# A change to a kernel

A Trainium2 kernel in Tile for eight cores. Each change is traced through the code before it is run; then its result is given, and at the end why.

## The inputs

From the reference program:

~~~python
D_MODEL = 1024
BATCH = 1
SEQ = 512
DEPTH = 2
GRID_W = 64
CTX_LEN = 256
Q_BLOCK = 128
ROPE_BASE = 10000.0
EPS = 1e-6
A_HEADS = 4
A_HD = 64
A_VD = 2 * A_HD
B_HEADS = 8
B_NOPE = 64
B_ROPE = 32
B_QK = B_NOPE + B_ROPE
B_VD = 64
B_QLORA = 384
B_KVLORA = 256
POOL_WINDOWS = (2, 4, 8, 16)
POOL_GROUP = 128
C_WIDTH = len(POOL_WINDOWS) * POOL_GROUP
D_WIDTH = 512
N_BRANCH = 4
BRANCH_W = 512
D_FF = 4 * D_MODEL
IN_SIZES = (2 * A_HEADS * A_HD, 2 * A_HEADS * A_HD, A_HEADS * A_VD,
            B_QLORA, B_KVLORA, B_ROPE,
            C_WIDTH,
            D_WIDTH, D_WIDTH, D_WIDTH,
            N_BRANCH * D_MODEL)
D_IN = sum(IN_SIZES)
kernel_name = 'hybrid_parallel_gated_diffusion_block'
_drawn_inputs = setup_float32
def setup_float32(seed: int = 0) -> dict:
    key = jax.random.key(0)
    ks = jax.random.split(key, 26)
    f32 = jnp.float32
    def nrm(k, shape, scale):
        return jax.random.normal(k, shape, f32) * scale
    def gain(k, shape, noise=0.05):
        return 1.0 + nrm(k, shape, noise)
    return {
        'x': nrm(ks[0], (BATCH, SEQ, D_MODEL), 1.0),
        'c': nrm(ks[1], (BATCH, D_MODEL), 1.0),
        'ctx': nrm(ks[2], (BATCH, CTX_LEN, D_MODEL), 1.0),
        'c_ctx': nrm(ks[3], (D_MODEL,), 1.0),
        'w_mod': nrm(ks[4], (DEPTH, D_MODEL, 6 * D_MODEL), D_MODEL ** -0.5),
        'b_mod': nrm(ks[5], (DEPTH, 6 * D_MODEL), 0.02),
        'g_norm1': gain(ks[6], (DEPTH, D_MODEL)),
        'g_norm2': gain(ks[7], (DEPTH, D_MODEL)),
        'w_in': nrm(ks[8], (DEPTH, D_MODEL, D_IN), D_MODEL ** -0.5),
        'gq_a': gain(ks[9], (DEPTH, A_HD)),
        'gk_a': gain(ks[10], (DEPTH, A_HD)),
        'lam_a': nrm(ks[11], (DEPTH, 4, A_HD), 0.1),
        'g_sub_a': gain(ks[12], (DEPTH, A_VD)),
        'g_cq': gain(ks[13], (DEPTH, B_QLORA)),
        'w_uq': nrm(ks[14], (DEPTH, B_QLORA, B_HEADS * B_QK), B_QLORA ** -0.5),
        'g_ckv': gain(ks[15], (DEPTH, B_KVLORA)),
        'w_ukv': nrm(ks[16], (DEPTH, B_KVLORA, B_HEADS * (B_NOPE + B_VD)), B_KVLORA ** -0.5),
        'gq_b': gain(ks[17], (DEPTH, B_QK)),
        'gk_b': gain(ks[18], (DEPTH, B_QK)),
        'w_pool': nrm(ks[19], (DEPTH, len(POOL_WINDOWS), POOL_GROUP, POOL_GROUP), POOL_GROUP ** -0.5),
        's_pool': gain(ks[20], (DEPTH, C_WIDTH), 0.1),
        'w_conv': nrm(ks[21], (DEPTH, 3, D_WIDTH), 3 ** -0.5),
        'w_branch': nrm(ks[22], (DEPTH, N_BRANCH, BRANCH_W, D_MODEL), BRANCH_W ** -0.5),
        'w_o': nrm(ks[23], (DEPTH, D_MODEL, D_MODEL), D_MODEL ** -0.5),
        'w_ff1': nrm(ks[24], (DEPTH, D_MODEL, D_FF), D_MODEL ** -0.5),
        'w_ff2': nrm(ks[25], (DEPTH, D_FF, D_MODEL), D_FF ** -0.5),
    }
def setup_float32(seed=0):
    import zlib
    import numpy as np
    out = dict(_drawn_inputs(seed))
    spreads = {}
    factors = {'gq_a': 8.0,
     'gk_a': 8.0,
     'lam_a': 3.855,
     'g_sub_a': 4.611,
     'g_cq': 8.0,
     'g_ckv': 8.0,
     'gq_b': 8.0,
     'gk_b': 8.0}
    for name, (base, spread) in spreads.items():
        noise = np.random.default_rng([zlib.crc32(name.encode()), seed]).standard_normal(out[name].shape)
        drawn = base * np.exp(spread * noise) if base else spread * noise
        out[name] = jnp.asarray(drawn.astype(out[name].dtype))
    for name, factor in factors.items():
        out[name] = (out[name] * factor).astype(out[name].dtype)
    return out
def setup_inputs():
    return {k: jnp.asarray(v).astype(jnp.bfloat16) for k, v in setup_float32(0).items()}
~~~

## The kernel

This version passes the check below. Parts that the changes do not touch are left out, as marked.

~~~python
import math
import numpy as np
import concourse.bass as bass
from concourse import mybir
from concourse.kernels.custom_comms import mesh
F32 = mybir.dt.float32
F16 = mybir.dt.float16
BF16 = mybir.dt.bfloat16
ACT = mybir.ActivationFunctionType
ALU = mybir.AluOpType
AX = mybir.AxisListType
G8 = [list(range(8))]
# ... lines 13 to 70 left out
def kernel(tc, ins, outs):
    nc = tc.nc
    V, S, P, T = nc.vector, nc.scalar, nc.gpsimd, nc.tensor
# ... lines 74 to 79 left out
    with contextlib.ExitStack() as st:
        st.enter_context(tc.manual_schedule(engines={mybir.EngineType.SP, mybir.EngineType.Pool}))
        cp = st.enter_context(tc.sbuf_pool(name="const", bufs=1))
# ... lines 83 to 85 left out
        sm = st.enter_context(tc.sbuf_pool(name="small", bufs=3))
# ... lines 87 to 90 left out
        def big(which=None):
            if which is None:
                which = order[0][turn[0] % len(order[0])]
                turn[0] += 1
            return pb.tile([128, 1024], F32, tag="p" + which, name="big")
        def tpt():
            return pt.tile([128, 1024], F16, tag="tp", name="tp")
        def tps():
            return pt.tile([128, 512], F32, tag="tp", name="tps")
        def keep_warm(n, tag):
            pw = big(tag)
            for _ in range(n):
                T.matmul(pw[:, 0:512].rearrange("p (a b) -> p a b", a=4), lhsT=ones[:], rhs=ones[:].unsqueeze(1).to_broadcast([128, 4, 128]), start=True, stop=True)
        def kp(a):
            return a.rearrange("(k p) n -> p k n", p=128)
        def load_mod(l, W, eng, dep=None):
            hs = []
            wmd = kp(ins["w_mod"][l])
            for i, tag in enumerate(("e1a", "e1b")):
                wm = ap.tile([128, 4, 768], BF16, tag=tag, name="wmod")
                if dep is not None and i == 0:
                    P.tensor_copy(wm[0:1, 0, 0:1], dep)
                for k in range(0, 4, 2):
                    eng.dma_start(out=wm[:, k:k + 2], in_=wmd[:, 4 * i + k:4 * i + k + 2])
                hs.append(wm)
# ... lines 116 to 126 left out
        def load_qkv(l, W, eng, a, b, step=4):
            src = kp(ins["w_in"][l])
            for k in range(0, 8, step):
                eng.dma_start(out=W["qkv"][:, k:k + step, a:b], in_=src[:, k:k + step, a:b])
# ... lines 131 to 143 left out
        def load_u(l, W, eng, dep=None):
            wu = ap.tile([128, 4352], BF16, tag="R8", name="wu")
            if dep is not None:
                P.tensor_copy(wu[0:1, 0:1], dep)
            wuq = wu[:, 0:2304].rearrange("p (k n) -> p k n", k=3)
            wukv = wu[:, 2304:4352].rearrange("p (k n) -> p k n", k=2)
# ... lines 150 to 159 stand in the diff
            for i, off in enumerate((O_PC, O_PX, O_PB) if part == 1 else ()):
                eng.dma_start(out=w2[:, :, 128 + 64 * i:192 + 64 * i], in_=src[:, :, bass.ds(pid * 64 + off, 64)])
            for n in ((2, 3, 0, 1) if part == 2 else ()):
                eng.dma_start(out=w2[:, :, 320 + 128 * n:448 + 128 * n], in_=src[:, :, bass.ds(pid * 128 + (O_G + 1024 * n), 128)])
        def load_p2_small(l, W):
            wpl = ap.tile([128, 64], BF16, tag="wpool", name="wpool")
            nc.sync.dma_start(out=wpl[:], in_=ins["w_pool"][l, 0])
            W["pool"] = wpl
            spl = ap.tile([64, 1], BF16, tag="spool", name="spool")
            nc.sync.dma_start(out=spl[:], in_=ins["s_pool"][l, bass.ds(pid * 64, 64)].unsqueeze(1), allow_slow_non_contiguous=True)
            W["spool"] = spl
            wcv = ap.tile([128, 3], BF16, tag="wconv", name="wconv")
            nc.sync.dma_start(out=wcv[64:128, :], in_=ins["w_conv"][l].rearrange("a c -> c a"), allow_slow_non_contiguous=True)
            W["conv"] = wcv
        def load_br(l, W, eng):
            wbr = ins["w_branch"][l]
            wbA = ap.tile([128, 4, 128], BF16, tag="wbA", name="wbA")
            eng.dma_start(out=wbA[:], in_=wbr[0].rearrange("(k p) d -> p k d", p=128))
            wbB = ap.tile([128, 4, 128], BF16, tag="wbB", name="wbB")
            eng.dma_start(out=wbB[:], in_=wbr[1].rearrange("(k p) d -> p k d", p=128))
            wbC = ap.tile([128, 8, 128], BF16, tag="wbC", name="wbC")
            eng.dma_start(out=wbC[0:64], in_=wbr[2].rearrange("(k p) d -> p k d", p=64))
            eng.dma_start(out=wbC[64:128], in_=wbr[3].rearrange("(k p) d -> p k d", p=64))
            W["bA"], W["bB"], W["bC"] = wbA, wbB, wbC
        def load_wo(l, W, eng):
            wo = ap.tile([128, 8, 1024], BF16, tag="R16", name="wo")
            for k in range(0, 8, 2):
                eng.dma_start(out=wo[:, k:k + 2], in_=kp(ins["w_o"][l])[:, k:k + 2])
            W["o"] = wo
        def load_f1(l, W, eng):
            w1 = ap.tile([128, 8, 512], BF16, tag="R13", name="wf1")
            for k in range(0, 8, 4):
                eng.dma_start(out=w1[:, k:k + 4], in_=kp(ins["w_ff1"][l])[:, k:k + 4])
            W["f1"] = w1
        def load_f2(l, W, eng, dep):
            wf2 = ap.tile([128, 4, 1024], BF16, tag="R8", name="wf2")
            P.tensor_copy(wf2[0:1, 0, 0:1], dep)
            for k in range(0, 4, 2):
                eng.dma_start(out=wf2[:, k:k + 2], in_=kp(ins["w_ff2"][l])[:, k:k + 2])
            W["f2"] = wf2
        W, Wn = {}, {}
        cc = cp.tile([128, 2, 8], BF16, name="cc")
        nc.sync.dma_start(out=cc[:, 0, :], in_=ins["c"][0].rearrange("(k p) -> p k", p=128), allow_slow_non_contiguous=True)
        nc.sync.dma_start(out=cc[:, 1, :], in_=ins["c_ctx"][:].rearrange("(k p) -> p k", p=128), allow_slow_non_contiguous=True)
        x0 = cp.tile([96, 1024], BF16, name="x0")
# ... lines 205 to 208 left out
        ident = cp.tile([128, 128], F16, name="ident")
        nc.sync.dma_start(out=ident[:], in_=id_d[:, :])
        new_qkv(W)
        src0 = kp(ins["w_in"][0])
# ... lines 213 to 218 stand in the diff
        cth = cp.tile([128, 2, 8], F32, name="cth")
        S.activation(cth[:], cc[:], ACT.Exp, scale=-1.0)
        csl = cp.tile([128, 2, 8], F32, name="csl")
        V.tensor_scalar(cth[:], cth[:], 1.0, None, ALU.add)
# ... lines 223 to 227 left out
        def rstd_act(out, src, parts, g, scale, mid=None):
            lnv = sm.tile([128, 32], F32, tag="rs_l", name="rs_l")
            S.activation(lnv[0:parts, 0:g], src, ACT.Ln, scale=scale, bias=eps[0:parts])
            S.activation(out, lnv[0:parts, 0:g], ACT.Exp, scale=-0.5)
        def mods_own(W):
# ... lines 233 to 237 left out
            mown = sm.tile([128, 6, 2], F32, tag="mown", name="mown")
            msum = sm.tile([128, 6, 2], F32, tag="msum", name="msum")
            pvv = ps[:, 0:24].rearrange("p (i b h) -> p i b h", i=6, b=2)
            V.tensor_copy(mown[:], pvv[:, :, :, 0])
            V.tensor_tensor(msum[:], mown[:], pvv[:, :, :, 1], ALU.add)
            V.tensor_tensor(mown[:], msum[:], W["bmod"][:].unsqueeze(2).to_broadcast([128, 6, 2]), ALU.add)
            return mown
        def mods_gather(l, W, mown):
# ... lines 246 to 249 left out
            for z, i in ((0, 1), (1, 4)):
                tmp = sm.tile([128, 8, 2], F32, tag="ab_t", name="ab_t")
                V.tensor_scalar(tmp[:], mv[:, i], 1.0, None, ALU.add)
                V.tensor_tensor(AB[:, z], tmp[:], W["gn"][:, z, :].unsqueeze(2).to_broadcast([128, 8, 2]), ALU.mult)
            return mv, AB
        def gt_rep(mv, z):
            i = (2, 5)[z]
            rep = t1_.tile([128, 8, 96], F16, tag="xn", name="mrep")
            sc = (0.5, 1.0)[z]
            P.tensor_scalar(rep[:, :, 0:64], mv[:, i, :, 0:1].to_broadcast([128, 8, 64]), sc, None, ALU.mult)
            P.tensor_scalar(rep[:, :, 64:96], mv[:, i, :, 1:2].to_broadcast([128, 8, 32]), sc, None, ALU.mult)
            return rep
        def gt_mm(rep, z, gt, tag):
            pg = big(tag)
            for k in range(8):
                T.matmul(pg[0:96, k * 128:(k + 1) * 128], lhsT=rep[:, k, :], rhs=ident[:], start=True, stop=True)
            S.copy(gt[:, z, 0:512], pg[0:96, 0:512])
            V.tensor_copy(gt[:, z, 512:1024], pg[0:96, 512:1024])
        def row_rstd(xh, nt):
            scr = t1_.tile([96, 1024], F16, tag="xn", name="sqscr")
            ss = sm.tile([128, 3], F32, tag="ss1", name="ss1")
# ... lines 271 to 310 left out
        def gate_load(dst, dep):
            P.tensor_copy(dst, dep)
        gate_load(W["qkv"][0:1, 4, 1536:1537], mods[0][1][0:1, 0, 0, 0:1])
        nc.sync.dma_start(out=W["qkv"][:, 4:8, 1536:2208], in_=src0[:, 4:8, 1536:2208])
        load_qkv(0, W, nc.sync, 0, 1024, 2)
        rope = cp.tile([96, 192], F32, name="rope")
# ... lines 317 to 319 left out
        for l in range(2):
# ... lines 321 to 323 left out
            NT = 768 if L0 else 512
# ... lines 325 to 330 left out
            hg = ap.tile([128, 8, 8 * nt], F16, tag="R16", name="hg")
            hLo = hx = None
            if L0:
# ... lines 334 to 339 left out
                ph = big("C")
# ... lines 341 to 344 left out
                for k0 in (0, 4):
                    ks = slice(k0, k0 + 4)
                    t = tp_.tile([128, 4, 96], F32, tag="h0_t", name="h0_t")
                    for a, b, c in ((0, 64, 0), (64, 96, 1)):
                        n = b - a
                        V.tensor_tensor(t[:, :, a:b], pv[:, ks, a:b], AB[:, 0, ks, c:c + 1].to_broadcast([128, 4, n]), ALU.mult)
                        V.tensor_tensor(t[:, :, a:b], t[:, :, a:b], mv[:, 0, ks, c:c + 1].to_broadcast([128, 4, n]), ALU.add)
                    S.copy(hT[:, ks, :], t[:])
                    (P if k0 == 0 else V).tensor_tensor(hLo[:, ks, :], t[:], hT[:, ks, :], ALU.subtract)
                mesh.tile_mesh_allgather_device(tc, hg[:], hT[:].rearrange("p k c -> p (k c)"), "R p f -> S p R f", replica_groups=G8)
                load_p2(0, W, nc.sync, 0)
                load_qkv(0, W, nc.sync, 1024, 1536, 4)
                load_u(0, W, nc.sync)
                load_p2(0, W, nc.sync, 1)
                load_p2(0, W, nc.sync, 2)
                load_p2_small(0, W)
                load_br(0, W, nc.sync)
                band = ap.tile([128, 5, 128], F16, tag="band", name="band")
                nc.sync.dma_start(out=band[:], in_=band_d[bass.ds(pid, 1)].rearrange("a p j t -> (a p) j t"))
            else:
# ... lines 365 to 378 stand in the diff
            P.tensor_tensor(S2[:, :, 32:64], rope[:, 96:128].unsqueeze(1).to_broadcast([96, 2, 32]), gb2[:, :, 0:32], ALU.mult)
            CB = ap.tile([96, 2, 32], F32, tag="CB", name="CB")
            SB = ap.tile([96, 2, 32], F32, tag="SB", name="SB")
            for z, o in ((0, 192), (1, 288)):
                P.tensor_tensor(CB[:, z], rope[:, 128:160], gb[:, o:o + 32], ALU.mult)
                P.tensor_tensor(SB[:, z, 0:16], rope[:, 160:176], gb[:, o + 16:o + 32], ALU.mult)
                P.tensor_tensor(SB[:, z, 16:32], rope[:, 176:192], gb[:, o:o + 16], ALU.mult)
            gnp = ap.tile([96, 64], F32, tag="gnp", name="gnp")
            P.tensor_tensor(gnp[:], gb[:, 128:192], gb[:, 224:288], ALU.mult)
            lp = ap.tile([128, 2, 64], F32, tag="lamp", name="lamp")
            ltv = W["lam"][:].rearrange("p (a b) -> p a b", a=4)
            P.tensor_tensor(lp[:], ltv[:, 0:4:2, :], ltv[:, 1:4:2, :], ALU.mult)
            ls = sm.tile([128, 2], F32, tag="lams", name="lams")
            V.reduce_sum(ls[:], lp[:], AX.X)
            le = sm.tile([128, 2], F32, tag="lame", name="lame")
            S.activation(le[:], ls[:], ACT.Exp)
            nlam = sm.tile([128, 1], F32, tag="nlam", name="nlam")
            V.tensor_tensor(nlam[:], le[:, 1:2], le[:, 0:1], ALU.subtract)
# ... lines 397 to 402 stand in the diff
                n = b - a
                for k in range(8):
                    T.matmul(ps[0:96, 0:n], lhsT=hT[:, k, :], rhs=wq[:, k, a:b], start=(k == 0), stop=(k == 7 and not lo))
# ... lines 406 to 408 left out
            def colproj(ps, c0, c1, po=0, ks=range(8)):
                m = c1 - c0
                for k in ks:
                    T.matmul(ps[po:po + m, 0:512], lhsT=w2[:, k, c0:c1], rhs=hgv[:, :, k, 0:64], start=(k == 0), stop=(k == 7))
                    if L0:
                        T.matmul(ps[po:po + m, 512:768], lhsT=w2[:, k, c0:c1], rhs=hgv[:, :, k, 64:96], start=(k == 0), stop=(k == 7))
# ... lines 415 to 418 left out
                QA, KA, EA = 0, 32, 128
                QB, KB, EB = 0, 64, 256
            exsA = ap.tile([128, 8, EA], F16, tag="e1a", name="exsA")
# ... lines 422 to 429 stand in the diff
                own_proj(p1[:, 512:1024], O_CKV, O_CKV + 288, L0)
                p2 = big("B")
                own_proj(p2[:, 0:512], O_KA, O_KA + 512, L0)
                own_proj(p2[:, 512:1024], O_QA, O_QA + 512, L0)
                sqt = ap.tile([96, 1024], F32, tag="t6", name="sqt")
                ss3 = sm.tile([96, 3], F32, tag="ss3", name="ss3")
                for j, (a, b) in enumerate(((0, 384), (512, 768), (768, 800))):
                    S.activation(sqt[:, a:b], p1[0:96, a:b], ACT.Square, scale=(b - a) ** -0.5, accum_out=ss3[:, j:j + 1])
                rs3 = sm.tile([96, 3], F32, tag="rs3", name="rs3")
                rstd_act(rs3[:], ss3[:], 96, 3, 1.0)
                lat16 = ap.tile([96, nhl, 640], F16, tag="mprod", name="lat16")
                if L0:
                    latn = ap.tile([96, 640], F32, tag="qBg", name="latn")
                    for (a, b, o, j) in ((0, 384, 0, 0), (512, 768, 384, 1)):
                        V.scalar_tensor_tensor(latn[:, o:o + b - a], p1[0:96, a:b], rs3[:, j:j + 1], gb[:, 320 + o:320 + o + b - a], ALU.mult, ALU.mult)
                        S.copy(lat16[:, 0, o:o + b - a], latn[:, o:o + b - a])
# ... lines 446 to 450 left out
                kr = sm.tile([96, 3, 32], F32, tag="kr", name="kr")
# ... lines 452 to 454 left out
                krt = sm.tile([96, 2, 32], F16, tag="krt", name="krt")
                P.tensor_tensor(kr[:, 2], kr[:, 0], kr[:, 1], ALU.add)
                P.tensor_copy(krt[:, 0], kr[:, 2])
                if L0:
                    P.tensor_tensor(krt[:, 1], kr[:, 2], krt[:, 0], ALU.subtract)
                for z in range(nhl):
                    P.tensor_copy(kB[:, :, z, 64:96], krt[:, z:z + 1, :].to_broadcast([96, 8, 32]))
                uc = ap.tile([128, 774], F32, tag="uc", name="uc")
                P.memset(uc[64:128, :], 0.0)
# ... lines 464 to 467 left out
                        j = z * 5 + i
                        T.transpose(tl[:, j * 96:(j + 1) * 96], lat16[:, z, i * 128:(i + 1) * 128], ident96)
                S.copy(latT[:], tl[:, 0:5 * nhl * 96].rearrange("p (j c) -> p j c", c=96))
# ... lines 471 to 480 stand in the diff
                V.tensor_tensor(v1, p2v, C2[:].unsqueeze(2).to_broadcast([96, 2, 8, 64]), ALU.mult)
                V.tensor_tensor(v2[:, :, :, 0:32], p2v[:, :, :, 32:64], S2[:, :, 0:32].unsqueeze(2).to_broadcast([96, 2, 8, 32]), ALU.mult)
                V.tensor_tensor(v2[:, :, :, 32:64], p2v[:, :, :, 0:32], S2[:, :, 32:64].unsqueeze(2).to_broadcast([96, 2, 8, 32]), ALU.mult)
# ... lines 484 to 486 left out
                pq = big("A")
# ... lines 488 to 492 left out
                S.copy(vsv[:, :, 0, 0:128], pv3)
                P.tensor_copy(vsv[:, :, 1, 0:128], vsv[:, :, 0, 0:128])
                pk = big("B")
# ... lines 496 to 501 left out
                pu = big("C")
                colproj(pu, 0, 128)
                rsb = rsA16[:].unsqueeze(2).to_broadcast([96, 16, 64])
                w1_ = tt1.rearrange("p (g d) -> p g d", d=64)
                w2_ = tt2.rearrange("p (g d) -> p g d", d=64)
                V.tensor_tensor(tt1, tt1, tt2, ALU.add)
                kqA = ap.tile([96, 2048 if L0 else 1024], F16, tag="x1", name="kqA")
                if L0:
# ... lines 510 to 513 left out
                    S.copy(kA[:, :, 0], kv_)
                    S.copy(qA[:, :, 0], w2_[:, 8:16])
# ... lines 516 to 521 left out
                ssB = sm.tile([96, 24], F32, tag="ssB", name="ssB")
# ... lines 523 to 529 left out
                u16 = ap.tile([128, NT], F16, tag="yB", name="u16")
                S.copy(u16[:], pu[:, 0:NT])
                S.copy(vsv[:, :, 0, 128:256], pk[0:96, 512:1024].rearrange("p (h d) -> p h d", d=128))
                P.tensor_copy(vsv[:, :, 1, 128:256], vsv[:, :, 0, 128:256])
                rsB = sm.tile([96, 24], F32, tag="rsB", name="rsB")
                lnB = sm.tile([96, 24], F32, tag="lnB", name="lnB")
                def rstdB():
                    S.activation(lnB[:, 0:16], ssB[:, 0:16], ACT.Ln, scale=1.0 / 64, bias=eps[0:96])
                    S.activation(lnB[:, 16:24], ssB[:, 16:24], ACT.Ln, scale=1.0 / 32, bias=eps[0:96])
                    S.activation(rsB[:], lnB[:], ACT.Exp, scale=-0.5)
# ... lines 540 to 542 left out
                for hp in range(2):
# ... lines 544 to 553 left out
                    for hh in range(2):
# ... lines 555 to 558 left out
                        else:
                            S.copy(dst, sr)
# ... lines 561 to 563 left out
                if L0:
# ... lines 565 to 567 left out
                    for m in range(2):
                        qd = exsA[:, :, QA + 48 * m:QA + 48 * m + 48].rearrange("p (h s) c -> p h s c", s=2)
                        S.copy(qd[:, :, :, 0:32], tqv[:, :, m, 0:64].rearrange("p h (s c) -> p h s c", s=2))
                        S.copy(qd[:, :, :, 32:48], tqv[:, :, m, 64:96].rearrange("p h (s c) -> p h s c", s=2))
# ... lines 572 to 578 left out
                vd = ap.tile([128, 6, 256], F16, tag="vd", name="vd")
                mesh.tile_mesh_alltoall_device(tc, vd[:], vs[:], "R (t p) S f -> S (R p) t f", sizes={"p": 16, "t": 6}, replica_groups=G8)
                pc_ = big("C")
                colproj(pc_, 128, 256)
# ... lines 583 to 588 stand in the diff
                r1 = tt2[:, 0:256].rearrange("p (h d) -> p h d", d=32)
                r2 = tt2[:, 256:512].rearrange("p (h d) -> p h d", d=32)
                for half in range(2):
# ... lines 592 to 595 left out
                    if L0:
                        S.copy(qB[:, hs, 0, 0:64], b1[:, hs])
# ... lines 598 to 601 left out
                S.copy(pcs[64:128, 0:NT], pc_[0:64, 0:NT])
# ... lines 603 to 605 left out
                pbp = big("A")
                colproj(pbp, 256, 320, 64)
                segs = [(0, 512, 1)] + ([(512, 768, 515)] if L0 else [])
                if L0:
                    V.tensor_tensor(b2, b2, gnb, ALU.mult)
                    S.copy(kB[:, :, 0, 0:64], b2)
                    V.tensor_tensor(r1, r1, r2, ALU.add)
                    V.tensor_tensor(r2, r1, rrb, ALU.mult)
                    V.tensor_tensor(kB[:, :, 1, 0:64], b2, kB[:, :, 0, 0:64], ALU.subtract)
                    S.copy(qB[:, :, 0, 64:96], r2)
                else:
                    V.tensor_tensor(kB[:, :, 0, 0:64], b2, gnb, ALU.mult)
                    V.tensor_tensor(r1, r1, r2, ALU.add)
                    V.tensor_tensor(qB[:, :, 0, 64:96], r1, rrb, ALU.mult)
                for a, b, o in segs:
                    V.tensor_tensor(uc[64:128, o:o + b - a], pcs[64:128, a:b], pc_[64:128, a:b], ALU.mult)
# ... lines 622 to 625 left out
                S.copy(d16[:], pd[:, 0:ntile * 64].rearrange("p (t c) -> p t c", c=64))
                S.preload_act_table_set("exp_and_others")
                qb = 48 if L0 else 32
                for hp in range(2):
# ... lines 630 to 635 left out
                    cpy = V.tensor_copy if hp else S.copy
                    cpy(dst[:, :, 0], src)
                    cpy(dst[:, :, 1], src)
                th = ap.tile([128, 4, NT], F16, tag="t6", name="th")
                def gate(n, tag, ks=range(8)):
                    pg = big(tag)
                    colproj(pg, 320 + 128 * n, 448 + 128 * n, 0, ks)
                    rest = range(ks[-1] + 1, 8)
                    return (lambda: colproj(pg, 320 + 128 * n, 448 + 128 * n, 0, rest)) if len(rest) else None, lambda: S.activation(th[:, n, :], pg[:, 0:NT], ACT.Tanh, scale=0.5)
                g2b, g2 = gate(2, "C", range(4))
                for hp in range(2):
# ... lines 647 to 651 left out
                    for s_ in range(2):
                        cpy = V.tensor_copy if hp else S.copy
# ... lines 654 to 656 left out
                exB = ap.tile([96, 8, EB], F16, tag="e2b", name="exB")
# ... lines 658 to 660 left out
                py = big("B")
# ... lines 662 to 671 left out
                _, g3 = gate(3, "C")
                ycp = ap.tile([128, NT], F16, tag="ycp", name="ycp")
                spf = sm.tile([64, 1], F32, tag="spf", name="spf")
                V.tensor_copy(spf[:], W["spool"][:])
                S.activation(ycp[0:64, :], py[0:64, 0:NT], ACT.Copy, scale=spf[:])
                g3()
                wcf = sm.tile([128, 3], F32, tag="wcf", name="wcf")
                V.tensor_copy(wcf[64:128], W["conv"][64:128])
                cacc = ap.tile([128, 768], F32, tag="mprod", name="cacc")
                cac2 = ap.tile([128, 768], F32, tag="macc", name="cac2")
                for a, b, o in segs:
                    n = b - a
                    V.tensor_scalar(cacc[64:128, a:b], uc[64:128, o:o + n], wcf[64:128, 1:2], None, ALU.mult)
                    V.scalar_tensor_tensor(cac2[64:128, a:b], uc[64:128, o - 1:o - 1 + n], wcf[64:128, 0:1], cacc[64:128, a:b], ALU.mult, ALU.add)
                    V.scalar_tensor_tensor(cacc[64:128, a:b], uc[64:128, o + 1:o + 1 + n], wcf[64:128, 2:3], cac2[64:128, a:b], ALU.mult, ALU.add)
                V.tensor_tensor(ycp[64:128, :], cacc[64:128, 0:NT], pbp[64:128, 0:NT], ALU.mult)
                nA = 384 if L0 else 256
                yg = ap.tile([128, 8 * (NT + 2 * nA)], F16, tag="R34", name="yg")
# ... lines 690 to 696 stand in the diff
                qBg = ap.tile([96, 2, nhl, nA], F16, tag="qBg", name="qBg")
                qAg = ap.tile([128, nhl, nA], F16, tag="qAg", name="qAg")
                for m in range(nhl):
                    cpy = P.tensor_copy if m else V.tensor_copy
# ... lines 701 to 703 left out
                for hh in range(2):
                    cpy = P.tensor_copy if hh else V.tensor_copy
# ... lines 706 to 713 left out
                def merge(n, first, last, tag):
                    box = {}
                    mms = []
                    for a, b, ta, tb_ in msx:
                        if n < 2:
                            ygn, wbn = (ygA, W["bA"]) if n == 0 else (ygB, W["bB"])
                            for h in range(4):
                                if a == 0:
                                    rhs = ygn[:, 2 * h:2 * h + 2, 0:256].rearrange("p s (r i) -> p r s i", i=32)
                                else:
                                    rhs = ygn[:, 2 * h:2 * h + 2, 256:384].rearrange("p s (r i) -> p r s i", i=16)
                                mms.append((a, b, wbn[:, h, :], rhs, h == 0, h == 3))
                        else:
                            rows = slice(0, 64) if n == 2 else slice(64, 128)
                            for r in range(8):
                                mms.append((a, b, W["bC"][rows, r, :], ygc[rows, r, a:b], r == 0, r == 7))
                    def mm(part):
                        if "pp" not in box:
                            box["pp"] = big(tag)
                        for a, b, w, rhs, st_, sp_ in part:
                            T.matmul(box["pp"][:, a:b], lhsT=w, rhs=rhs, start=st_, stop=sp_)
                    def tail():
                        pp = box["pp"]
                        if first:
# ... lines 738 to 744 stand in the diff
                        for a, b, ta, tb_ in msx:
                            w = tb_ - ta
                            V.tensor_tensor(ms[:, :, ta:tb_], macc[:, a:b].rearrange("p (r i) -> p r i", i=w), mprod[:, a:b].rearrange("p (r i) -> p r i", i=w), ALU.add)
                    tail.is_tail = True
                    return [(lambda part=mms[i:i + 4]: mm(part)) for i in range(0, len(mms), 4)] + [tail]
                def max_exp(ps, nk, scale, pout):
                    mx = sm.tile([128, 1], F32, tag="mx", name="mx")
                    V.reduce_max(mx[:], ps[:, 0:nk], AX.X)
                    nb = sm.tile([128, 1], F32, tag="nb", name="nb")
                    V.tensor_scalar(nb[:], mx[:], -scale, None, ALU.mult)
                    sden = sm.tile([128, 1], F32, tag="sden", name="sden")
                    S.activation(pout[:, 0:nk], ps[:, 0:nk], ACT.Exp, scale=scale, bias=nb[:], accum_out=sden[:])
                    return sden
                def diag(sden, second):
                    rd = sm.tile([128, 1], F32, tag="rd", name="rd")
# ... lines 760 to 766 left out
                def ptrans(pairs, nkt, dsts):
                    step = 3 if nkt == 6 else 2
                    for g, t0 in enumerate(range(0, nkt, step)):
# ... lines 770 to 774 left out
                        if g == 0:
                            S.copy(dsts(t0, step), src)
# ... lines 777 to 779 left out
                def scoreA(co, a, m):
                    ps = big()
                    qs = slice(256, 384) if co else slice(a * 128, a * 128 + 128)
                    for c0, c1, ka, kb in SEG[co]:
                        if L0:
                            for z in range(2):
                                kz = KA + (m * 2 + z) * 96
                                T.matmul(ps[:, c0:c1], lhsT=qAg[:, m, qs], rhs=exA[:, :, kz + ka:kz + kb].rearrange("p r (t i) -> p t r i", i=16), start=(z == 0), stop=(z == 1))
                        else:
                            rows = slice(m * 64, m * 64 + 64)
                            T.matmul(ps[:, c0:c1], lhsT=qAg[rows, 0, qs],
                                     rhs=exA[rows, :, KA + ka:KA + kb].rearrange("p r (t i) -> p t r i", i=16), start=True, stop=True)
                    nk = 256 if co else 768
                    pe = tp_.tile([128, 768], F16, tag="peA%d" % m, name="peA")
                    return lambda: (pe, max_exp(ps, nk, 0.125, pe))
                def scoreB(co, a, hh):
                    ps = big()
                    qs = slice(256, 384) if co else slice(a * 128, a * 128 + 128)
                    pairs = ((0, 0), (0, 1), (1, 0)) if L0 else ((0, 0),)
                    for c0, c1, ka, kb in SEG[co]:
                        for i, (zq, zk) in enumerate(pairs):
                            kz = KB + (hh * nhl + zk) * 96
                            T.matmul(ps[:, c0:c1], lhsT=qBg[:, hh, zq, qs], rhs=exB[:, :, kz + ka:kz + kb].rearrange("p r (t i) -> p t r i", i=16), start=(i == 0), stop=(i == len(pairs) - 1))
# ... lines 803 to 818 left out
                def endA1():
# ... lines 820 to 824 left out
                    S.copy(yAu[:, 0:nA], po[:, 0:nA])
                    eA["po"] = yAu
                    eA["sq"] = sqA
                def endA2():
                    po = tps()
                    T.matmul(po[:, 0:nA], lhsT=ones[:], rhs=eA["sq"][:, 0:nA], start=True, stop=True)
                    rA = ap.tile([128, 2, 384], F32, tag="uc", name="rA")
                    S.activation(rA[:, 0, 0:nA], po[:, 0:nA], ACT.Ln, scale=1.0 / 128, bias=eps[:])
                    S.activation(rA[:, 1, 0:nA], rA[:, 0, 0:nA], ACT.Exp, scale=-0.5)
# ... lines 834 to 837 left out
                def endB(hh):
# ... lines 839 to 841 left out
                    S.copy(yB[rows, :], po[rows, 0:nA])
# ... lines 843 to 849 left out
                tiles = [("A", co, a, m) for co, a in cos for m in range(2)] + [("B", co, a, hh) for hh in range(2) for co, a in cos]
                n_t = len(tiles)
                gt = ap.tile([96, 2, 1024], F16, tag="gt", name="gt")
                reps = [gt_rep(mv, 0)]
                load_f2(l, W, nc.sync, ygc[0:1, 0, 0:1])
                load_f1(l, W, nc.sync)
                load_wo(l, W, nc.sync)
# ... lines 857 to 863 stand in the diff
                soon = []
                started = [False]
                defer = []
                for i in range(n_t + 2):
# ... lines 868 to 879 stand in the diff
                        defer.pop(0)()
                    if 1 <= i <= n_t:
                        kind, co, a, x = tiles[i - 1]
                        dgs[i - 1] = diag(sc[i - 1][1], x if kind == "A" else 0)
                    if i >= 2:
                        kind, co, a, x = tiles[i - 2]
                        nkt = 2 if co else 6
                        if kind == "A":
                            if x == 1:
                                ptrans([(sc[j][0], dgs[j]) for j in (i - 3, i - 2)], nkt, dA(co, a))
                                if (co, a) == cos[-1]:
                                    soon += [endA1, endA2, endA3, lambda: started.__setitem__(0, True)]
                        else:
                            ptrans([(sc[i - 2][0], dgs[i - 2])], nkt, dB(co, a, x))
                            if (co, a) == cos[-1]:
                                if x == 0:
                                    soon.append(lambda: endB(0))
                                else:
                                    while soon:
                                        soon.pop(0)()
# ... lines 900 to 911 stand in the diff
                    fill.pop(0)()
                while fillA:
                    fillA.pop(0)()
                gt_mm(reps[1], 1, gt, "B")
                for f in merge(1, False, True, "A"):
                    f()
                keep_warm(8, "C")
            mr = ap.tile([128, 8, nt], F16, tag="qBmr", name="mr")
            mesh.tile_mesh_alltoall_device(tc, mr[:], ms[:], "R p S f -> S p R f", replica_groups=G8)
            if L0:
                load_mod(1, Wn, nc.sync, mr[0:1, 0, 0:1])
                load_mod_small(1, Wn)
                new_qkv(Wn)
# ... lines 925 to 928 left out
            for j, (c0, c1) in enumerate(((0, 512), (512, 768), (768, 1024))):
                pw = tps()
                for k in range(8):
# ... lines 932 to 937 stand in the diff
            def send_h2(g):
                mesh.tile_mesh_allgather_device(tc, hg2[:, g], h2[:, 4 * g:4 * g + 4].rearrange("p k c -> p (k c)"), "R p f -> S p R f", replica_groups=G8)
            modulate16(x1, rs, mv, AB, 1, 3, nt, h2, after=send_h2)
            h2v = hg2[:].rearrange("p g r (k c) -> p g r k c", k=4)
# ... lines 942 to 947 stand in the diff
                if g == 0:
                    pfs[m] = big()
                pf = pfs[m]
# ... lines 951 to 956 left out
            for m in range(4):
# ... lines 958 to 962 left out
                S.activation(ar[:, 0:NT], pf[:, 0:NT], ACT.Relu)
# ... lines 964 to 966 left out
                if L0 and m == 0:
                    gate_load(Wn["qkv"][0:1, 0, 1536:1537], hg2[0:1, 1, 0, 0:1])
                    load_qkv(1, Wn, nc.sync, 1536, 2208, 4)
                    load_qkv(1, Wn, nc.sync, 0, 1024, 2)
                    load_qkv(1, Wn, nc.sync, 1024, 1536, 4)
            if L0:
                load_p1_small(1, Wn)
# ... lines 974 to 976 left out
            for ci, (c0, c1, tg) in enumerate(chunks):
                w = c1 - c0
                fp = ap.tile([128, ntile, w], F16, tag=("e1a", "e1b", "qBg")[ci], name="fpt")
                fr = ap.tile([nt, 8, w], F16, tag=("e2a", "e2b", "PTB")[ci], name="frt")
                per = 1024 // w
                for t in range(0, ntile, per):
                    m = min(per, ntile - t)
                    pf = big()
                    for tt in range(m):
                        for k in range(4):
                            T.matmul(pf[:, tt * w:(tt + 1) * w], lhsT=aT[:, k, (t + tt) * 128:(t + tt + 1) * 128], rhs=W["f2"][:, k, c0:c1], start=(k == 0), stop=(k == 3))
                    h = m // 2
                    S.copy(fp[:, t:t + h, :], pf[:, 0:h * w].rearrange("p (t f) -> p t f", t=h))
                    V.tensor_copy(fp[:, t + h:t + m, :], pf[:, h * w:m * w].rearrange("p (t f) -> p t f", t=m - h))
                mesh.tile_mesh_alltoall_device(tc, fr[:], fp[:], "R (S p) t f -> S (t p) R f", sizes={"p": 16, "t": ntile}, replica_groups=G8)
# ... lines 992 to 999 stand in the diff
                pz = tps()
                for r in range(8):
                    T.matmul(pz[0:nt, 0:w], lhsT=ident[0:nt, 0:nt], rhs=frs[ci][:, r, :], start=(r == 0), stop=(r == 7))
                V.tensor_tensor(x2[0:nt, cs], pz[0:nt, 0:w], gt[0:nt, 1, cs], ALU.mult)
                if L0:
                    V.tensor_tensor(x2[0:nt, cs], x2[0:nt, cs], x1[0:nt, cs], ALU.add)
                else:
                    ob = ap.tile([64, w], BF16, tag=("uc", "macc", "mprod")[ci], name="ob")
                    V.tensor_tensor(ob[:], x2[0:nt, cs], x1[0:nt, cs], ALU.add)
                    if ci == 0:
                        ogt = ap.tile([64, 8192], BF16, tag="R34", name="ogt")
                    ogs = ogt[:, 8 * c0:8 * c1].rearrange("p (r f) -> p r f", r=8)
                    mesh.tile_mesh_allgather_device(tc, ogs, ob[:], "R p f -> S p R f", replica_groups=G8)
# ... lines 1013 to 1017 stand in the diff
~~~

## The check

Each version is built for the chip and then run in the instruction-level simulator with its race detector on. The run must end, and the outputs must be finite and agree with the reference within bounds. A version can fail by a data race, a semaphore race, a deadlock, NaN or inf, wrong values, a read of memory that it has not written, or a refusal by the build. The simulator fills memory that was never written with NaN and refuses most reads of bytes that still belong to an earlier tile. Tile gives a tile its slot at its first write; tiles of one tag take their slots in the order in which the code first writes them, while other ready work may be reordered; a deadlock over slots is found when the kernel is built.

## Change 1, to the kernel above

~~~diff
--- before.py
+++ after.py
@@ -150,10 +150,12 @@
             eng.dma_start(out=wuq, in_=kp(ins["w_uq"][l]))
             eng.dma_start(out=wukv, in_=kp(ins["w_ukv"][l]))
             W["uq"], W["ukv"] = wuq, wukv
-        def load_p2(l, W, eng, part):
+        def load_p2(l, W, eng, part, dep=None):
             src = kp(ins["w_in"][l])
             if part == 0:
                 W["ph2"] = ap.tile([128, 8, 832], BF16, tag="R13", name="wph2")
+                if dep is not None:
+                    P.tensor_copy(W["ph2"][0:1, 0, 0:1], dep)
                 eng.dma_start(out=W["ph2"][:, :, 0:128], in_=src[:, :, bass.ds(pid // 2 * 128 + O_POOL, 128)])
                 return
             w2 = W["ph2"]
@@ -213,6 +215,8 @@
         nc.sync.dma_start(out=W["qkv"][:, 0:4, 1536:2208], in_=src0[:, 0:4, 1536:2208])
         eps = cp.tile([128, 1], F32, name="eps")
         V.memset(eps[:], EPS)
+        onef = cp.tile([128, 1], F32, name="onef")
+        V.memset(onef[:], 1.0)
         ones = cp.tile([128, 128], BF16, name="ones")
         P.memset(ones[:], 1.0)
         cT = cp.tile([128, 8, 4], F16, name="cT")
@@ -365,14 +369,10 @@
                 rs = row_rstd([xres[:, 0:512], xres[:, 512:768], xres[:, 768:1024]], 96)
                 hx = ap.tile([128, 8, 64], F16, tag="hLo", name="hx")
                 modulate16(xres, rs, mv, AB, 0, 0, 96, hT, hx)
-                load_p2_small(1, W)
                 mesh.tile_mesh_allgather_device(tc, hg[:], hx[:].rearrange("p k c -> p (k c)"), "R p f -> S p R f", replica_groups=G8)
-                gate_load(W["ph2"][0:1, 0, 576:577], hg[0:1, 0, 0:1])
-                load_p2(1, W, nc.sync, 2)
-                load_br(1, W, nc.sync)
             hgv = hg[:].rearrange("p r (k c) -> p r k c", k=8)
-            C2 = ap.tile([96, 2, 64], F32, tag="C2", name="C2")
-            S2 = ap.tile([96, 2, 64], F32, tag="S2", name="S2")
+            C2 = ap.tile([96, 2, 64], F32 if L0 else F16, tag="C2", name="C2")
+            S2 = ap.tile([96, 2, 64], F32 if L0 else F16, tag="S2", name="S2")
             gb2 = gb[:, 0:128].rearrange("p (z d) -> p z d", z=2)
             P.tensor_tensor(C2[:], rope[:, 0:64].unsqueeze(1).to_broadcast([96, 2, 64]), gb2, ALU.mult)
             P.tensor_tensor(S2[:, :, 0:32], rope[:, 64:96].unsqueeze(1).to_broadcast([96, 2, 32]), gb2[:, :, 32:64], ALU.mult)
@@ -397,6 +397,12 @@
             V.tensor_scalar(nlam[:], nlam[:], -lam_init, None, ALU.add)
             gsub = sm.tile([128, 1], F32, tag="gsub", name="gsub")
             V.tensor_scalar(gsub[:], W["gs"][:], 1.0 - lam_init, None, ALU.mult)
+            if not L0:
+                load_p2(1, W, nc.sync, 0, hg[0:1, 0, 0:1])
+                load_p2(1, W, nc.sync, 1)
+                load_p2_small(1, W)
+                load_p2(1, W, nc.sync, 2)
+                load_br(1, W, nc.sync)
             wq = W["qkv"]
             w2 = W["ph2"] if "ph2" in W else None
             def own_proj(ps, a, b, lo):
@@ -422,8 +428,9 @@
             exsB = ap.tile([96, 8, EB], F16, tag="e1b", name="exsB")
             vs = ap.tile([96, 8, 256], F16, tag="vsh2", name="vs")
             vsv = vs[:].rearrange("p (h s) f -> p h s f", s=2)
-            ptmp = ap.tile([96, 2048], F32, tag="e2b", name="ptmp")
-            tt1, tt2 = ptmp[:, 0:1024], ptmp[:, 1024:2048]
+            if L0:
+                ptmp = ap.tile([96, 2048], F32, tag="e2b", name="ptmp")
+                tt1, tt2 = ptmp[:, 0:1024], ptmp[:, 1024:2048]
             with tc.manual_schedule(engines={mybir.EngineType.PE, mybir.EngineType.Activation, mybir.EngineType.DVE}):
                 p1 = big("A")
                 own_proj(p1[:, 0:512], O_CQ, O_CQ + 384, L0)
@@ -471,10 +478,16 @@
                 def sq_a():
                     S.activation(sqt[:], p2[0:96, :], ACT.Square)
                 sq_a()
-                p2v = p2[0:96, :].rearrange("p (z g d) -> p z g d", z=2, d=64)
+                if L0:
+                    p2v = p2[0:96, :].rearrange("p (z g d) -> p z g d", z=2, d=64)
+                else:
+                    h16 = ap.tile([96, 4096], F16, tag="e2b", name="h16")
+                    S.copy(h16[:, 0:1024], p2[0:96, :])
+                    p2v = h16[:, 0:1024].rearrange("p (z g d) -> p z g d", z=2, d=64)
+                    tt1, tt2 = h16[:, 1024:2048], h16[:, 2048:3072]
                 ssA16 = sm.tile([96, 16], F32, tag="ss16", name="ss16")
                 V.reduce_sum(ssA16[:], sqt[:].rearrange("p (g d) -> p g d", d=64), AX.X)
-                rsA16 = sm.tile([96, 16], F32, tag="rs16", name="rs16")
+                rsA16 = sm.tile([96, 16], F32 if L0 else F16, tag="rs16", name="rs16")
                 rstd_act(rsA16[:], ssA16[:], 96, 16, 1.0 / 64)
                 v1 = tt1.rearrange("p (z g d) -> p z g d", z=2, d=64)
                 v2 = tt2.rearrange("p (z g d) -> p z g d", z=2, d=64)
@@ -583,6 +596,9 @@
                 pd = tps()
                 for t in range(ntile):
                     T.matmul(pd[:, t * 64:(t + 1) * 64], lhsT=u16[:, t * 128:(t + 1) * 128], rhs=W["pool"][:], start=True, stop=True)
+                if not L0:
+                    ptmp = ap.tile([96, 2048], F32, tag="e2b", name="ptmp")
+                    tt1, tt2 = ptmp[:, 0:1024], ptmp[:, 1024:2048]
                 qB = ap.tile([96, 8, nhl, 96], F16, tag="qBmr", name="qB")
                 b1 = tt1[:, 0:512].rearrange("p (h d) -> p h d", d=64)
                 b2 = tt1[:, 512:1024].rearrange("p (h d) -> p h d", d=64)
@@ -690,7 +706,6 @@
                 ygc = yg[:, 0:8 * NT].rearrange("p (r f) -> p r f", r=8)
                 ygA = yg[:, 8 * NT:8 * (NT + nA)].rearrange("p (r f) -> p r f", r=8)
                 ygB = yg[:, 8 * (NT + nA):8 * (NT + 2 * nA)].rearrange("p (r f) -> p r f", r=8)
-                gate(0, "B")[1]()
                 turn[0] = 0
                 order[0] = "AB"
                 mesh.tile_mesh_allgather_device(tc, ygc, ycp[:], "R p f -> S p R f", replica_groups=G8)
@@ -738,7 +753,10 @@
                             V.scalar_tensor_tensor(macc[:, 0:NT], th[:, n, :], 1.0, pp[:, 0:NT], ALU.add, ALU.mult)
                             return
                         mprod = ap.tile([128, 768], F16, tag="mprod", name="mprod")
-                        V.scalar_tensor_tensor(mprod[:, 0:NT], th[:, n, :], 1.0, pp[:, 0:NT], ALU.add, ALU.mult)
+                        if n < 2:
+                            V.scalar_tensor_tensor(mprod[:, 0:NT], th[:, n, :], 2.0, pp[:, 0:NT], ALU.mult, ALU.mult)
+                        else:
+                            V.scalar_tensor_tensor(mprod[:, 0:NT], th[:, n, :], 1.0, pp[:, 0:NT], ALU.add, ALU.mult)
                         if not last:
                             V.tensor_tensor(macc[:, 0:NT], macc[:, 0:NT], mprod[:, 0:NT], ALU.add)
                             return
@@ -857,7 +875,30 @@
                 def gt0():
                     gt_mm(reps[0], 0, gt, "C")
                     reps.append(gt_rep(mv, 1))
-                fill = merge(2, True, False, "C") + merge(3, False, False, "C") + [gt0]
+                def late_gate(n):
+                    box = {}
+                    c0, c1 = 320 + 128 * n, 448 + 128 * n
+                    def mm(ks):
+                        if "pg" not in box:
+                            box["pg"] = big("C")
+                        colproj(box["pg"], c0, c1, 0, ks)
+                    def ev_a():
+                        box["e"] = ap.tile([128, 774], F32, tag="uc", name="eg")
+                        S.activation(box["e"][:, 0:NT], box["pg"][:, 0:NT], ACT.Exp, scale=-1.0)
+                    def ev_b():
+                        S.activation(box["e"][:, 0:NT], box["e"][:, 0:NT], ACT.Ln, bias=onef[:])
+                    def ev_c():
+                        S.activation(th[:, n, :], box["e"][:, 0:NT], ACT.Exp, scale=-1.0)
+                    for f in (ev_a, ev_b, ev_c):
+                        f.is_tail = True
+                    w = 2 if L0 else 4
+                    return [(lambda ks=range(k, k + w): mm(ks)) for k in range(0, 8, w)] + [ev_a], ev_b, ev_c
+                def spread(lst, b, c):
+                    return lst[:1] + [b] + lst[1:2] + [c] + lst[2:]
+                ga, gb_, gc_ = late_gate(0)
+                fill = ga + spread(merge(2, True, False, "C"), gb_, gc_)
+                ga, gb_, gc_ = late_gate(1)
+                fill += ga + spread(merge(3, False, False, "C"), gb_, gc_) + [gt0]
                 fillA = merge(0, False, False, "C")
                 nB = len([t for t in tiles if t[0] == "B"])
                 sc, dgs = {}, {}
@@ -868,12 +909,8 @@
                     if soon:
                         soon.pop(0)()
                     if i == 0:
-                        first_two = [scoreA(tiles[j][1], tiles[j][2], tiles[j][3]) for j in range(2)]
-                        gate(1, "C")[1]()
                         S.preload_act_table_set("natural_log_exp_and_others")
-                    if i < 2:
-                        sc[i] = first_two[i]()
-                    elif i < n_t:
+                    if i < n_t:
                         kind, co, a, x = tiles[i]
                         sc[i] = (scoreA(co, a, x) if kind == "A" else scoreB(co, a, x))()
                     while defer:
@@ -900,12 +937,13 @@
                                     endB(1)
                     if i >= 1 and i < n_t:
                         q = fill if fill else (fillA if started[0] else [])
-                        if q:
-                            f = q.pop(0)
-                            if getattr(f, "is_tail", False):
-                                defer.append(f)
-                            else:
-                                f()
+                        n_mm = len([f for f in q if not getattr(f, "is_tail", False)])
+                        for _ in range(2 if n_mm > n_t - 1 - i else 1):
+                            if q and not getattr(q[0], "is_tail", False):
+                                q.pop(0)()
+                            if q and getattr(q[0], "is_tail", False):
+                                defer.append(q.pop(0))
+                                break
                 while defer:
                     defer.pop(0)()
                 while fill:
@@ -932,6 +970,7 @@
                     T.matmul(pw[0:nt, 0:c1 - c0], lhsT=mr[:, k, :], rhs=W["o"][:, k, c0:c1], start=(k == 0), stop=(k == 7))
                 V.tensor_tensor(x1[0:nt, c0:c1], pw[0:nt, 0:c1 - c0], gt[0:nt, 0, c0:c1], ALU.mult)
                 (V if j else P).tensor_tensor(x1[0:nt, c0:c1], x1[0:nt, c0:c1], xin[0:nt, c0:c1], ALU.add)
+            keep_warm(7, "C")
             rs = row_rstd([x1[0:nt, 0:512], x1[0:nt, 512:768], x1[0:nt, 768:1024]], nt)
             h2 = ap.tile([128, 8, nt], F16, tag="vsh2", name="h2")
             hg2 = ap.tile([128, 2, 8, 4 * nt], F16, tag="R16", name="hg2")
@@ -942,6 +981,7 @@
             if L0:
                 mown = mods_own(Wn)
                 mods[1] = mods_gather(1, Wn, mown)
+            keep_warm(9, "C")
             aT = ap.tile([128, 4, NT], F16, tag="t6", name="aT")
             pfs = {}
             def ff1(m, g):
@@ -992,8 +1032,6 @@
                 frs.append(fr)
             if L0:
                 load_u(1, Wn, nc.sync, frs[2][0:1, 0, 0:1])
-                load_p2(1, Wn, nc.sync, 0)
-                load_p2(1, Wn, nc.sync, 1)
             for ci, (c0, c1, tg) in enumerate(chunks):
                 cs = slice(c0, c1)
                 w = c1 - c0
@@ -1013,5 +1051,6 @@
                     ov = outs[0][0].rearrange("(r p) d -> p r d", p=64)
                     nc.sync.dma_start(out=ov[:, :, cs], in_=ogs)
             if L0:
+                keep_warm(14, "A")
                 xres = x2
                 W = Wn
~~~

### Trace

1. The hunks, in order.
 - `load_p2` gains `dep`, a GpSimd write into `wph2` (tag R13).
 - `onef` is a new [128,1] constant.
 - The layer 1 loads move from before C2/S2 to after `gsub`, and the part 0 and 1 loads leave the end of layer 0. C2 and S2 become F16 in layer 1.
 - Layer 1 gets `h16` on tag e2b, and `ptmp` is created later there. `rsA16` becomes F16 in layer 1.
 - `gate(0,"B")` and `gate(1,"C")` go, and `first_two` goes.
 - The merge multiplier changes for n < 2.
 - `late_gate` comes in, with tile `eg` on tag "uc" and PSUM `big("C")`. `spread` and a new fill pacing come with it.
 - `keep_warm` is added on "C" (7 and 9 matmuls) and "A" (14).

2. Gate arithmetic. Does the new form equal the old one? Before, `th` was tanh(x/2), and (th+1)·pp is 2·sigmoid(x)·pp. Now `ev_a` gives exp(-x), `ev_b` gives ln(1+exp(-x)) with `bias=onef[:]`, and `ev_c` gives exp of its negative, which is sigmoid(x). `ALU.mult, ALU.mult` with 2.0 gives 2·sigmoid(x)·pp. Only n = 2 is merged with `first`, so the macc branch never sees gates 0 or 1. The values agree.

3. `onef` is written by `V.memset` near the top, before any `ev_b`. `ap.tile([96, 4096], F16, tag="e2b")` is 8192 bytes a partition, as is `ptmp` [96,2048] F32, so the tag does not grow. In layer 1, `h16[:, 0:1024]` is written by `S.copy` before `p2v` is read, and tt1 and tt2 are the next two 1024-element ranges.

4. The moved loads. Who writes `W["ph2"]` before `w2 = W["ph2"] if "ph2" in W else None`? In layer 1 `load_p2(1, W, nc.sync, 0, hg[...])` stands a few lines earlier and sets it. The `dep` copy reads `hg`, so the DMA into that tile follows the gather. `load_p2_small` and `load_br` come before their readers. This closes.

5. Fill schedule in layer 0. `nA = 384` with query ranges 0:128, 128:256 and 256:384 gives three entries in `cos`, so 6 A tiles, 6 B tiles and `n_t` = 12. With w = 2 each late gate has four matmul steps m0..m3, then Ea. `merge(2,...)` has two column segments of eight matmuls, so 16 matmuls in four parts and a tail. `spread` gives p0, Eb, p1, Ec, p2, p3, T. The whole list is m0 m1 m2 m3 Ea p0 Eb p1 Ec p2 p3 T2, the same again for gate 1 (primed), then gt0: 17 steps that are not tails.

6. The first trips. `2 if n_mm > n_t - 1 - i else 1` compares with 11 - i.
 - i=1: 17 > 10, m0 and m1.
 - i=2: 15 > 9, m2 and m3, then Ea is deferred.
 - i=3: `while defer` runs Ea; p0 follows, Eb is deferred.
 - i=4: Eb; p1; Ec deferred.
 - i=5: Ec; p2 and p3; T2 deferred.
 - i=6: T2; 9 > 5, m0' and m1'.
 - i=7: 7 > 4, m2' and m3'; Ea' deferred.
 - i=8: Ea' runs; p0'; Eb' deferred.
 - i=9: the defer loop runs Eb'. Ec' comes later still, at i=10.

7. PSUM tag "C". Does a merge part write while a gate tile waits to be read? p0 is issued after Ea has read `pg` in the same trip, m0' after T2 has read `pp`, and p0' after Ea'. Each reader precedes the next writer in code order, so the slot can pass on.

8. SBUF tag "uc" has another user: `rA = ap.tile([128, 2, 384], F32, tag="uc", name="rA")` in `endA2`. When is it written? The last A tile is index 5, so at i=7 `soon += [endA1, endA2, endA3, ...]`. One entry is popped at the top of each trip: endA1 at i=8, endA2 at i=9. The top of trip 9 stands before that trip's `while defer`.

9. The Activation order is therefore:
 - i=8: Ea' writes the second `eg`.
 - i=9, top: `S.activation(rA[:, 0, 0:nA], po[:, 0:nA], ACT.Ln, ...)`, the first write of `rA`.
 - i=9, defer: Eb', which reads and writes `eg`.
 - i=10: Ec', which reads `eg`.

 Activation is under `manual_schedule` here, so this order is not rearranged.

10. Is there a second slot for "uc"? The line that opens `ap` is left out. With two slots a tag, R34 (35328 bytes, for `qkv`), R16 (16384), R13 (13312) and R8 (8704) would take 147456 bytes. Two each of e1a (at least 6144), e1b (6144), e2a (8192), e2b (8192) and t6 (6144) add 69632, making 217088. The Trainium skill's SBUF page gives about 208 KiB usable a partition, 212992 bytes. Two slots do not fit, so `ap` has one slot per tag.

11. With one slot, `rA` can take it only after the second `eg` is released, and the release needs Eb' and Ec'. Both stand behind `rA`'s write on Activation, which the Trainium skill's PSUM page calls a strict FIFO. `rA` waits for Ec', and Ec' waits behind `rA`. The first `eg` does not suffer this: Ec runs at i=5, before any end function. The cycle needs no particular timing.

12. Remaining places. `keep_warm` uses `big("C")` and `big("A")` with start and stop set and no reader; its `ones` operand is initialised. `rsA16` in F16 is written by ScalarE to SBUF, which accepts it. These show no earlier failure.

13. Forecast: the deciding fault is the slot cycle on "uc" in layer 0 between `eg` of gate 1 and `rA`. It is certain on every schedule, and the build, which looks for slot deadlocks, should report it before a value is computed. What remains uncertain is the unseen pool line, supported by the byte sum.

Verdict before the run: it deadlocks (chance of passing: 4 in 100).

### Result

The version deadlocked.

~~~text
concourse.bass_interp.DeadlockException: Deadlock detected!
Tile rA_1107 (needed by I-1108, InstActivation from kernel.py::850) is waiting for a slot of tag 'uc' of pool 'a' (bufs=1); all of that tag's slots are held by eg_1084.
Tile tps_1134 (needed by I-1135, InstMatmult from kernel.py::791) is waiting for a slot of tag 'tp' of pool 'ptp' (bufs=2); all of that tag's slots are held by tps_1105, tps_1129.
If the tiles on a line above must be live at the same time, raise bufs= for their tag or give some of them another tag.
Core 0, ins I-1109, InstActivation from kernel.py::851 deadlocked waiting for instruction I-1108, InstActivation from kernel.py::850 to complete in instruction I-1109
Core 0, ins I-1123, InstActivation from kernel.py::774 deadlocked waiting for instruction I-1109, InstActivation from kernel.py::851 to start in instruction I-1123
Core 0, ins I-1124, InstActivation from kernel.py::889 deadlocked waiting for instruction I-1123, InstActivation from kernel.py::774 to start in instruction I-1124
Core 0, ins I-1133, InstTensorCopy from kernel.py::794 deadlocked waiting for instruction I-1124, InstActivation from kernel.py::889 to start in instruction I-1133
Core 0, ins I-1136, InstMatmult from kernel.py::791 deadlocked waiting for instruction I-1135, InstMatmult from kernel.py::791 to start in instruction I-1136
Core 0, ins I-1137, InstMatmult from kernel.py::791 deadlocked waiting for instruction I-1136, InstMatmult from kernel.py::791 to start in instruction I-1137
Core 0, ins I-1138, InstTensorCopy from kernel.py::796 deadlocked waiting for instruction I-1135, InstMatmult from kernel.py::791 to complete in instruction I-1138
Core 0, ins I-1138, InstTensorCopy from kernel.py::796 deadlocked waiting for instruction I-1137, InstMatmult from kernel.py::791 to complete in instruction I-1138
Core 0, ins I-1138, InstTensorCopy from kernel.py::796 deadlocked waiting for instruction
~~~

## Trying a fix

Steps 8 to 11 already found this: `rA_1107` at line 850 is `endA2`'s tile on tag 'uc' (bufs=1), and `eg_1084` is gate 1's `eg`, still held for `ev_b` and `ev_c`. The `tps_1134` line is a consequence. Layer 1 repeats it: Ea' at i=6, `endA2` at i=7.

~~~diff
--- before.py
+++ after.py
@@ -883,21 +883,14 @@
                             box["pg"] = big("C")
                         colproj(box["pg"], c0, c1, 0, ks)
-                    def ev_a():
+                    def ev():
                         box["e"] = ap.tile([128, 774], F32, tag="uc", name="eg")
                         S.activation(box["e"][:, 0:NT], box["pg"][:, 0:NT], ACT.Exp, scale=-1.0)
-                    def ev_b():
                         S.activation(box["e"][:, 0:NT], box["e"][:, 0:NT], ACT.Ln, bias=onef[:])
-                    def ev_c():
                         S.activation(th[:, n, :], box["e"][:, 0:NT], ACT.Exp, scale=-1.0)
-                    for f in (ev_a, ev_b, ev_c):
-                        f.is_tail = True
+                    ev.is_tail = True
                     w = 2 if L0 else 4
-                    return [(lambda ks=range(k, k + w): mm(ks)) for k in range(0, 8, w)] + [ev_a], ev_b, ev_c
-                def spread(lst, b, c):
-                    return lst[:1] + [b] + lst[1:2] + [c] + lst[2:]
-                ga, gb_, gc_ = late_gate(0)
-                fill = ga + spread(merge(2, True, False, "C"), gb_, gc_)
-                ga, gb_, gc_ = late_gate(1)
-                fill += ga + spread(merge(3, False, False, "C"), gb_, gc_) + [gt0]
+                    return [(lambda ks=range(k, k + w): mm(ks)) for k in range(0, 8, w)] + [ev]
+                fill = late_gate(0) + merge(2, True, False, "C")
+                fill += late_gate(1) + merge(3, False, False, "C") + [gt0]
                 fillA = merge(0, False, False, "C")
                 nB = len([t for t in tiles if t[0] == "B"])
~~~

One deferred tail now writes, reads and finishes `eg`. Recounted, gate 1's tail runs at i=7 in layer 0 and i=4 in layer 1, both before `endA2`, so `rA` waits only for earlier Activation work. No space is added. The fill finishes sooner: `gt0` falls at i=10 and one part of `merge(0)` may run at i=11 after `started`. Tag "C" readers still precede the next writers. The remaining risk is a second fault that the build's deadlock hid. Chance of passing: 80 in 100.

The patched version passed the check.

The run confirms that finishing `eg` inside one deferred `ev` clears the slot cycle, and no second fault followed; the patched version was not run on a chip. The patch cures the fault. It gives up the change's spreading of the three gate activations over successive trips. Holding `endA2` back until `ev_c` has run would also avoid this cycle and keep the spreading; that was not tried. The try's count for i=11 is too low. `merge(0)` has four matmuls for each of two column segments, so two parts and a tail. `started` is set at the top of that trip, and 2 > 0 lets both parts run there, with the tail deferred to i=12. The trips of both layers rest on the left-out `cos` and `msx`, so they are likely, not shown.

## Why change 1 failed

A tile waits until its tag's slot is released; with one slot, the last reader of the old tile must therefore not stand behind the new tile's first write on an engine that keeps its order. The message gives this slot rule, and `manual_schedule` fixes the order. It also shows the cycle: `rA` needs the slot that `eg_1084` holds, and the Activation instruction at line 889, which is the `Ln` of `ev_b` on that `eg`, waits through I-1123 and I-1109 for I-1108, the first write of `rA`. In the passing kernel `endA2` used this tag too, but the convolution had finished with its own tile there and no gate tile took it.

On a chip. The build stops while the instructions are being ordered, so no program exists and nothing reaches a chip.

The trace in hindsight. The forecast was right. Steps 8, 9 and 11 decided it, and the recounted trips of step 6 hold.

Step 10 inferred one slot from a size sum, because the line opening `ap` is left out; `new_qkv` is also unprinted, so its place among the allocations was taken on trust. The message settles it with `bufs=1`. Step 5 inferred the three entries of `cos` from the query ranges, since its definition is left out. The result agrees with the order drawn from them. The trace named no second fault, and the patched version passed.

To carry over. When a change gives a new temporary an existing single-slot tag and splits its uses over deferred steps, list every other tile of that tag. Check that none is first written after the temporary's first write while a remaining use of the temporary must wait for that new write, behind it on an engine that keeps its order or through a chain of waits over other engines.
